# A change to a kernel

A Trainium2 kernel in raw Bass. Each change is traced through the code before it is run; then its result is given, and at the end why.

## The inputs

From the reference program:

~~~python
D_MODEL = 2048
BATCH = 1
SEQ = 512
DEPTH = 2
CHUNK = 64
HEAD_DIM = 64
D_MIX = D_MODEL
A_HEADS = (D_MIX // 2) // HEAD_DIM
A_WIDTH = A_HEADS * HEAD_DIM
A_LEFT_CHUNKS = 8
A_BAND = (A_LEFT_CHUNKS + 1) * CHUNK
MAX_REL_DIST = 128
B_HEADS = (D_MIX - A_WIDTH) // HEAD_DIM
B_WIDTH = B_HEADS * HEAD_DIM
B_KV_HEADS = max(1, B_HEADS // 8)
B_KV_WIDTH = B_KV_HEADS * HEAD_DIM
B_WINDOW = 128
B_BAND_CHUNKS = max(1, B_WINDOW // CHUNK)
B_BAND = B_BAND_CHUNKS * CHUNK
ROPE_THETA = 10000.0
EPS = 1e-6
NEG = -1e30
COL_SIZES = [A_WIDTH, A_WIDTH, A_WIDTH, A_WIDTH, B_WIDTH, B_KV_WIDTH, B_KV_WIDTH, B_WIDTH]
D_IN = sum(COL_SIZES)
SPLITS = [int(v) for v in np.cumsum(COL_SIZES)[:-1]]
kernel_name = "hybrid_chunked_relbias_swa_sink_gated"
_drawn_inputs = setup_inputs
def setup_inputs(seed: int = 0) -> dict:
    key = jax.random.key(seed)
    ks = jax.random.split(key, 8)
    x = jax.random.normal(ks[0], (BATCH, SEQ, D_MODEL), jnp.float32)
    norm_g = 1.0 + 0.02 * jax.random.normal(ks[1], (DEPTH, D_MODEL), jnp.float32)
    w_in = jax.random.normal(ks[2], (DEPTH, D_MODEL, D_IN), jnp.float32) * (D_MODEL ** -0.5)
    a_rel_bias = 0.1 * jax.random.normal(ks[3], (DEPTH, A_HEADS, 2 * MAX_REL_DIST + 1), jnp.float32)
    b_sinks = 0.5 * jax.random.normal(ks[4], (DEPTH, B_HEADS), jnp.float32)
    w_out = jax.random.normal(ks[5], (DEPTH, D_MIX, D_MODEL), jnp.float32) * (D_MIX ** -0.5)
    final_norm_g = 1.0 + 0.02 * jax.random.normal(ks[6], (D_MODEL,), jnp.float32)
    return {"x": x, "norm_g": norm_g, "w_in": w_in, "a_rel_bias": a_rel_bias,
            "b_sinks": b_sinks, "w_out": w_out, "final_norm_g": final_norm_g}
def setup_inputs(seed=0):
    import zlib
    import numpy as np
    out = dict(_drawn_inputs(seed))
    spreads = {}
    factors = {'norm_g': 8.0, 'a_rel_bias': 8.0, 'b_sinks': 8.0, 'final_norm_g': 2.79}
    for name, (base, spread) in spreads.items():
        noise = np.random.default_rng([zlib.crc32(name.encode()), seed]).standard_normal(out[name].shape)
        drawn = base * np.exp(spread * noise) if base else spread * noise
        out[name] = __import__('jax').numpy.asarray(drawn.astype(out[name].dtype))
    for name, factor in factors.items():
        out[name] = (out[name] * factor).astype(out[name].dtype)
    return out
~~~

## The kernel

This version passes the check below. Parts that the changes do not touch are left out, as marked.

~~~python
from contextlib import ExitStack
import numpy as np
import concourse.bass as bass
from concourse import mybir
F32 = mybir.dt.float32
F32R = mybir.dt.float32r
ALU = mybir.AluOpType
ACT = mybir.ActivationFunctionType
P = 128
SEQ = 512
D_MODEL = 2048
DEPTH = 2
HEAD_DIM = 64
CHUNK = 64
# ... lines 15 to 17 left out
REL = 257
EPS = 1e-6
ROPE_THETA = 10000.0
SCALE = HEAD_DIM ** -0.5
NEG = -1e30
LOWEST = 3.0e38
KT = D_MODEL // P
QT = SEQ // P
PAIRS = A_WIDTH // P
PTS = 4
KC = KT // PTS
A_SLOTS = 4 * PAIRS
IN_TILES = (4 * A_WIDTH + 2 * B_WIDTH + 2 * KV_WIDTH) // P
OUT_TILES = D_MODEL // P
TILES = IN_TILES + OUT_TILES
W_PAD = 2
E_A = 8
E_B = 4
E_LAYER = PAIRS * (E_A + E_B)
V_LAYER = PAIRS + 1
ROPES = PAIRS + 1
ROWS_LAYER = 2 * (PAIRS - 1) * (PTS - 1)
PV_A = (6, 11)
PV_B = (5, 7)
TURN_A = tuple(range(2, 2 + E_A))
TURN_B = (2, 3, 5, 6)
# ... lines 44 to 49 stand in the diff
PT_B = 896
PT_COLS = 2 * PT_B
N_CONST = 5
def trunk(nc, xT, w, rb, sinks, gains, cos, sin, eye, flip, ext, xs, out):
    with ExitStack() as ctx:
# ... lines 55 to 58 left out
        def sem(name):
            return ctx.enter_context(nc.semaphore(name))
        act_hi = sb("act_hi", [P, KT, SEQ], F32R)
        act_lo = sb("act_lo", [P, KT, SEQ], F32R)
        xy = sb("xy", [P, KT, SEQ])
        w_raw = sb("w_raw", [P, 2, KT * P])
        w_hi = sb("w_hi", [P, 2, KT * P], F32R)
        w_lo = sb("w_lo", [P, 2, KT * P], F32R)
# ... lines 67 to 73 left out
        probs = sb("probs", [P, 2, SEQ])
        temp = sb("temp", [P, 7, SEQ])
        rstd = sb("rstd", [P, SEQ])
        r_cols = sb("r_cols", [P, QT])
        cos_sb = sb("cos_sb", [P, SEQ])
        sin_sb = sb("sin_sb", [P, SEQ])
        eye_sb = sb("eye_sb", [P, P])
        flip_sb = sb("flip_sb", [P, P])
        ones_sb = sb("ones_sb", [P, P])
        mask_b = sb("mask_b", [P, 192])
        gain_sb = sb("gain_sb", [P, (DEPTH + 1) * KT])
        nsink = sb("nsink", [P, DEPTH * 2 * PAIRS])
        psink = sb("psink", [P, DEPTH * 2 * PAIRS])
        psink_now = sb("psink_now", [P, 2])
        nsink_now = sb("nsink_now", [P, 2])
        eps_sb = sb("eps_sb", [P, 1])
        scrap = sb("scrap", [P, 2])
# ... lines 91 to 95 left out
        t_q, t_k, t_sw, t_ot, t_gate, t_graw, t_cos = (temp[:, i, :] for i in range(7))
        t_v = t_q
        res = [t_q, t_k]
        sq = [t_sw, t_ot]
        acc = [t_graw, t_gate]
        ext_sb = temp[0:2 * PAIRS * DEPTH, 0:2, :].rearrange("p a b -> p (a b)")[:, 0:EXT]
# ... lines 102 to 104 left out
        ps_s = [bank("ps_s0"), bank("ps_s1")]
        ps_t = [bank("ps_t0"), bank("ps_t1")]
        ps_o = [bank("ps_o0"), bank("ps_o1")]
        const_in = sem("const_in")
        gains_in = sem("gains_in")
        const_set = sem("const_set")
        rb_in = sem("rb_in")
        ext_made = sem("ext_made")
# ... lines 113 to 119 stand in the diff
        h_lo_done = sem("h_lo_done")
        w_hi_done = sem("w_hi_done")
        w_lo_done = sem("w_lo_done")
        proj_done = sem("proj_done")
        rows_done = sem("rows_done")
# ... lines 125 to 131 stand in the diff
        sqrt_done = sem("sqrt_done")
        root_done = sem("root_done")
        spread_done = sem("spread_done")
# ... lines 135 to 140 left out
        k_done = sem("k_done")
# ... lines 142 to 161 left out
        y_hi_done = sem("y_hi_done")
        y_lo_done = [sem("y_lo_done0"), sem("y_lo_done1")]
        res_in = [sem("res_in0"), sem("res_in1")]
# ... lines 165 to 170 stand in the diff
        w_v = w.rearrange("n p c -> (n p) c")
        block = ctx.enter_context(nc.Block())
        def tile0(L):
# ... lines 174 to 182 left out
        def chunk(c):
            return slice(c * KC * P, (c + 1) * KC * P)
# ... lines 185 to 188 left out
        def xy_tile(j):
            if isinstance(j, int):
                return xy[:, j, :]
            return xy[:, bass.ds(j, 1), :].rearrange("p o s -> p (o s)")
        def turned_views(kind, pt, ps, e):
            if kind == "a":
                i = e % QT
                first = pt[:, i * P:(i + 1) * P]
                dst = bass.AP(tensor=first.tensor, offset=first.offset,
                              ap=[list(first.ap[0]), [PT_STEP, i + 1], [1, P]])
                return dst, ps[:, 0:(i + 1) * P].rearrange("p (k c) -> p k c", c=P)
            first = e // 2 * PT_B
# ... lines 201 to 208 stand in the diff
        def _(sp):
            def prefetch(T, s):
                sp.wait_ge(w_lo_done, T * PTS + (s + 1) * PTS)
                sp.dma_start(w_raw[:, s % 2, :], w_v[bass.ds(T * P + (s + 2) * P, P), :]).then_inc(w_in[s % 2], 16)
            def load_strips(L, a):
                pair = ext[bass.ds((L * PAIRS + a) * 2, 2), :]
                top = bass.AP(tensor=pair.tensor, offset=pair.offset, ap=[[1, 64], [EXT, 2], [1, SEQ]])
                end = bass.AP(tensor=pair.tensor, offset=pair.offset + 64, ap=[[1, 64], [EXT, 2], [1, SEQ - CHUNK]])
# ... lines 217 to 249 stand in the diff
                load_strips(L, 0)
                with sp.Fori(1, PAIRS) as u:
                    for s in range(4):
                        prefetch(T + u * 4, s)
                    load_strips(L, u)
                for s in range(4):
                    prefetch(T + A_SLOTS, s)
                with sp.Fori(1, PAIRS) as u:
# ... lines 258 to 264 stand in the diff
                    prefetch(T + IN_TILES, s)
# ... lines 266 to 281 stand in the diff
                wh = w_hi[:, n % 2, k * P:(k + 1) * P]
                wl = w_lo[:, n % 2, k * P:(k + 1) * P]
# ... lines 284 to 295 stand in the diff
                    mm = product(ps[:, :], s, k, k == 0, last)
                    if last:
                        mm.then_inc(proj_done, 1)
                if count:
                    mm.then_inc(rows_done, 1)
            def wait_bank(T, s):
                pe.wait_ge(proj_free, T + (s - 1))
            def turn_v(v):
                pe.wait_ge(proj_free, v)
                for t in range(QT):
                    mm = pe.transpose(ps_o[0][:, t * P:(t + 1) * P], t_v[:, t * P:(t + 1) * P], eye_sb[:, :])
                mm.then_inc(v_turned, 1)
            def scores_a(g, v, e0, e):
                h, i = divmod(e, QT)
                if e == 0:
                    pe.wait_ge(q_done, g + 1)
                    pe.wait_ge(k_done, v + 1)
# ... lines 313 to 315 left out
                dst = ps_s[e % 2][:, 0:n]
                qs = q_st[:, h, i * P:(i + 1) * P]
                pe.matmul(dst, qs, k_hi2[:, h, 0:n], start=True, stop=False)
                pe.matmul(dst, qs, k_lo2[:, h, 0:n], start=False, stop=True).then_inc(s_done, 1)
            def turn_a(e0, e):
# ... lines 321 to 327 left out
                mm.then_inc(turned, 1)
# ... lines 329 to 405 left out
            def mean_square(L):
                for src, ready, count in ((acc[1], acc_done[1], L * (KT // 2 - 1) + (KT // 2 - 1)),
                                          (acc[0], acc_done[0], L * (KT // 2) + KT // 2),
                                          (sq[1], sq_done, L * KT + KT)):
                    pe.wait_ge(ready, count)
                    for t in range(QT):
                        mm = pe.matmul(ps_s[0][:, t:t + 1], src[:, t * P:(t + 1) * P], ones_sb[:, 0:1],
                                       start=src is acc[1] and t == 0, stop=src is sq[1] and t == QT - 1,
                                       skip_group_check=True)
                mm.then_inc(ms_done, 1)
            def spread(L):
                pe.wait_ge(root_done, L + 1)
                for t in range(QT):
                    mm = pe.matmul(ps_s[1][:, t * P:(t + 1) * P], r_cols[:, t:t + 1].to_broadcast([P, P]), eye_sb[:, :],
                                   start=True, stop=True)
                mm.then_inc(spread_done, 1)
            pe.sem_inc(proj_done, 1)
            pe.sem_inc(rows_done, PTS - 1)
# ... lines 424 to 440 stand in the diff
                unit(T + (A_SLOTS + 4), 2, att_b(L, 0, 0), True)
                with pe.Fori(2, PAIRS // 2 + 1) as u:
                    unit(T + (u * 2 + (A_SLOTS + 2)), 2, att_b(L, u - 1, 0), False)
# ... lines 444 to 453 left out
                for pt in range(PTS):
                    attend(last_att, pt)
                    for k, part in passes[pt * n:(pt + 1) * n]:
                        if part == "hi":
                            if k % KC == 0:
                                pe.wait_ge(w_lo_done, O * PTS + (k // KC + 1))
# ... lines 460 to 462 left out
                        mm = pe.matmul(ps_proj[0][:, :], (w_lo if part == "lo of w" else w_hi)[:, 0, k * P:(k + 1) * P],
                                       (act_lo if part == "lo" else act_hi)[:, k, :],
                                       start=k == 0 and part == "hi", stop=False)
                mm.then_inc(part_done, 1)
# ... lines 467 to 470 left out
                for s in range(2):
                    project(O, s, PTS - 1, ks=[KT - 1], ready=y_ready if s == 0 else None)
                with pe.Fori(1, OUT_TILES // 2) as o:
                    for s in range(2):
                        pe.wait_ge(x_ready, L * KT + (o * 2 + (KT + s - 1)))
                        for pt in range(PTS):
                            project(O + o * 2, s, pt, count=s == 1 and pt < PTS - 1)
            mean_square(DEPTH)
            spread(DEPTH)
        @block.scalar
        def _(act):
            def copy(dst, src, scale=1.0):
                return nc.scalar.activation(dst, src, ACT.Copy, scale=scale)
            def split_w(T, s, c, part=None):
                if c == 0:
                    act.wait_ge(w_in[s % 2], T * 8 + ((s - s % 2) * 8 + 16))
                if part is not None and c == 0:
                    act.wait_ge(part_done, part + 1)
                if c == (0 if part is None else PTS - 1):
                    act.wait_ge(proj_done, T + s)
                copy(w_hi[:, s % 2, chunk(c)], w_raw[:, s % 2, chunk(c)]).then_inc(w_hi_done, 1)
            def hi_v_a(v):
                act.wait_ge(v_turned, v + 1)
                copy(v_st[:, 0:1024].rearrange("p (t r c) -> p t r c", t=QT, c=64)[:, :, 0::3, :],
                     ps_o[0][:, :].rearrange("p (t r c) -> p t r c", t=QT, c=64)).then_inc(v_hi_done, 1)
            def hi_v_b(v):
                act.wait_ge(v_turned, v + 1)
                for kv in range(2):
                    src = ps_o[0][:, :].rearrange("p (t r c) -> p t r c", t=QT, c=64)[:, :, kv, :]
                    copy(b_v[:, kv, :, 0:64], src)
                    last = copy(b_v[:, kv, :, 128:192], src)
                last.then_inc(v_hi_done, 1)
            def hi_q(src_ready, g, reverse):
                src_ready()
                for h in range(2):
                    rows = slice(64 * h, 64 * h + 64)
                    dst = q_st[rows, h, :].rearrange("p (t c) -> p t c", t=QT)
                    src = t_q[rows, :].rearrange("p (t c) -> p t c", t=QT)
                    last = copy(dst, src[:, :, ::-1] if reverse else src, scale=SCALE)
                last.then_inc(q_hi_done, 1)
            def hi_k(src_ready):
# ... lines 512 to 515 left out
                last.then_inc(k_hi_done, 1)
# ... lines 517 to 545 left out
            def half_out(g, h):
                act.wait_ge(o_done, g * 2 + (h + 1))
                copy(t_ot[64 * h:64 * h + 64, :], ps_o[h][64 - 64 * h:128 - 64 * h, :]).then_inc(o_half, 1)
# ... lines 549 to 551 left out
            def attend(att, p, other=lambda: None):
                kind, g, v, e0, kv = att
                steps, turn, pv = (E_A, TURN_A, PV_A) if kind == "a" else (E_B, TURN_B, PV_B)
# ... lines 555 to 562 left out
            def square(L, j, half, par):
                act.wait_ge(x_ready, L * KT + (j + 1))
                act.wait_ge(acc_done[par], L * (KT // 2 - par) + half)
                nc.scalar.activation(sq[par], xy_tile(j), ACT.Square).then_inc(sq_done, 1)
            def unit(T, L, slots, att, last, nxt, extra=()):
                for s in range(slots):
                    for pt in range(PTS):
# ... lines 570 to 575 left out
                        if p == 1 and att is not None:
                            gate(T, -4 if att[0] == "a" or last == "vb" else -1, att[1])
                        duties(T, L, p, nxt)
                        if p >= slots * PTS - len(extra):
                            extra[p - slots * PTS]()
# ... lines 581 to 589 stand in the diff
                        hi_q(lambda: act.wait_ge(rope_done, L * ROPES + 1), g, False)
                    if p == 14:
                        hi_k(lambda: act.wait_ge(rope_done, L * ROPES + 2))
                if kind == "b":
                    if p == 6:
                        hi_q(lambda: act.wait_ge(rope_done, v), g, False)
            def load_table(column):
                copy(scrap[:, column:column + 1], eps_sb[:, :])
            def root(L):
                act.wait_ge(ms_done, L + 1)
# ... lines 600 to 617 stand in the diff
                        act.wait_ge(proj_done, T + 1)
# ... lines 619 to 639 stand in the diff
                unit(T + (A_SLOTS + 4), L, 2, att_b(L, 0, 0), "vb", ("b", pair_b(L, 1), L * ROPES + 3))
                with act.Fori(2, PAIRS // 2 + 1) as u:
# ... lines 642 to 648 left out
                def hi_y(k):
                    if k % KC == 0 and k // KC < PTS - 1:
                        act.wait_ge(rows_done, L * ROWS_LAYER + (ROWS_LAYER // 2 + k // KC + 1))
                    if k == KT - KC:
                        act.wait_ge(proj_done, O + 1)
                    if k in (0, KT - 2, KT - 1):
                        act.wait_ge(y_done, pair_b(L, PAIRS - 1) + {0: -1, KT - 2: 0, KT - 1: 1}[k])
                    copy(act_hi[:, k, :], xy[:, k, :]).then_inc(y_hi_done, 1)
# ... lines 657 to 678 left out
                square(L + 1, 0, 0, 0)
                with act.Fori(1, OUT_TILES // 2) as o:
                    for s in range(2):
                        for pt in range(PTS):
# ... lines 683 to 690 stand in the diff
                if scale is None:
                    return nc.vector.tensor_tensor(dst, src, hi, ALU.subtract)
                return nc.vector.scalar_tensor_tensor(out=dst, in0=src, scalar=scale, in1=hi, op0=ALU.mult,
                                                      op1=ALU.subtract)
            def split_w(T, s, c):
# ... lines 696 to 701 stand in the diff
                                               op0=ALU.mult, op1=ALU.mult).then_inc(proj_free, 1)
            def swap(T, s, src):
                dve.wait_ge(proj_free, T + (s + 1))
                for r in range(4):
                    last = nc.vector.tensor_copy(t_sw[32 * r:32 * r + 32, :], src[32 * (r ^ 1):32 * (r ^ 1) + 32, :])
                last.then_inc(swapped, 1)
            def lo_q(g, reverse):
                dve.wait_ge(q_hi_done, g + 1)
                for h in range(2):
                    own, other = slice(64 * h, 64 * h + 64), slice(64 - 64 * h, 128 - 64 * h)
                    dst = q_st[other, h, :].rearrange("p (t c) -> p t c", t=QT)
                    hi = q_st[own, h, :].bitcast(F32).rearrange("p (t c) -> p t c", t=QT)
                    src = t_q[own, :].rearrange("p (t c) -> p t c", t=QT)
                    last = low(dst, src[:, :, ::-1] if reverse else src, hi, SCALE)
                last.then_inc(q_done, 1)
            def lo_k(v):
                dve.wait_ge(k_hi_done, v + 1)
                for h in range(2):
                    own = slice(64 * h, 64 * h + 64)
                    for half in range(2):
                        last = low(k_lo2[64 * half:64 * half + 64, h, :], t_k[own, :], k_hi2[own, h, :].bitcast(F32))
                last.then_inc(k_done, 1)
# ... lines 724 to 781 left out
            def gated(g, tile):
                dve.wait_ge(o_sum, g * 2 + 2)
                dve.wait_ge(gate_done, g + 1)
                nc.vector.tensor_tensor(xy_tile(tile), xy_tile(tile), t_gate, ALU.mult).then_inc(y_done, 1)
            def gate(g):
                dve.wait_ge(tanh_done, g + 1)
                nc.vector.scalar_tensor_tensor(out=t_gate, in0=t_gate, scalar=1.0, in1=t_graw, op0=ALU.add,
                                               op1=ALU.mult).then_inc(gate_done, 1)
            def take_sinks(L, b):
                col = (L * PAIRS + b) * 2
                nc.vector.tensor_copy(nsink_now[:, :], nsink[:, bass.ds(col, 2)]).then_inc(sink_copied, 1)
                nc.vector.tensor_copy(psink_now[:, :], psink[:, bass.ds(col, 2)]).then_inc(sink_copied, 1)
                dve.wait_ge(sink_copied, col + 2)
            def attend(att, p, L, ab, tile, other=lambda: None):
                kind, g, v, e0, kv = att
                steps, turn, pv = (E_A, TURN_A, PV_A) if kind == "a" else (E_B, TURN_B, PV_B)
# ... lines 798 to 810 left out
                if p < steps:
                    invert(kind, e0, p, (L * PAIRS + ab) * E_B)
            def duties(T, L, p, nxt):
                kind, g, v, b = nxt
# ... lines 815 to 828 stand in the diff
                        take(T, 1, t_q)
                        lo_q(g, True)
                    if p == 12:
                        take(T, 2, t_k)
# ... lines 833 to 870 left out
            def residual(L, j, half, par, n):
                dve.wait_ge(proj_done, n + 2)
                dve.wait_ge(res_in[par], (L * (OUT_TILES // 2) + half) * 16 + 16)
                nc.vector.tensor_tensor(xy_tile(j), ps_proj[par][:, :], res[par], ALU.add
                                        ).then_inc(x_ready, 1)
                dve.wait_ge(x_ready, L * KT + (KT + 1 + j))
                dve.sem_inc(proj_free, 1)
            def last_residual(L):
                dve.wait_ge(proj_done, tile0(L) + 1)
                dve.wait_ge(res_in[1], L * (OUT_TILES // 2 * 16))
                nc.vector.tensor_tensor(xy[:, KT - 1, :], ps_proj[1][:, :], res[1], ALU.add).then_inc(x_ready, 1)
                dve.wait_ge(x_ready, L * KT + KT)
                dve.sem_inc(proj_free, 1)
            def sum_odd(L, j, half, src=sq[1]):
                dve.wait_ge(sq_done, L * KT + (j + 1))
                if isinstance(half, int) and half == 0:
                    nc.vector.tensor_copy(acc[1], src).then_inc(acc_done[1], 1)
                else:
                    dve.wait_ge(acc_done[1], L * (KT // 2 - 1) + half)
                    nc.vector.tensor_tensor(acc[1], acc[1], src, ALU.add).then_inc(acc_done[1], 1)
            def invert_root(L):
                dve.wait_ge(sqrt_done, L + 1)
                nc.vector.reciprocal(r_cols[:, :], r_cols[:, :]).then_inc(root_done, 1)
            def take_rstd(L):
                dve.wait_ge(spread_done, L + 1)
                nc.vector.tensor_copy(rstd[:, :], ps_s[1][:, :]).then_inc(rstd_done, 1)
                dve.wait_ge(rstd_done, L + 1)
            nc.vector.memset(ones_sb[:, :], 1.0).then_inc(const_set, 1)
            nc.vector.memset(eps_sb[:, :], EPS).then_inc(const_set, 1)
# ... lines 900 to 903 left out
            nc.vector.memset(strips[64:P, :, SEQ - CHUNK:SEQ], NEG).then_inc(const_set, 1)
            with dve.Fori(0, DEPTH) as L:
                T = tile0(L)
# ... lines 907 to 941 stand in the diff
                     ("b0", pair_b(L, 0), L * V_LAYER + PAIRS, 0))
                dve.wait_ge(pads_zero, L + 1)
                carry_wait(dve)
# ... lines 945 to 953 left out
                def lo_y(k):
                    if k % 2:
                        dve.wait_ge(y_hi_done, L * KT + (k + 1))
                        low(act_lo[:, k, :], xy[:, k, :], act_hi[:, k, :].bitcast(F32)).then_inc(y_lo_done[1], 1)
# ... lines 958 to 977 left out
                for first in (True, False):
# ... lines 979 to 988 left out
                    else:
                        with dve.Fori(2, OUT_TILES // 2) as o:
                            body(o)
# ... lines 992 to 1011 stand in the diff
                pool.wait_ge(swapped, r + 1)
# ... lines 1013 to 1034 stand in the diff
                rope(B + 1, t_q, L * ROPES)
                rope(B + 2, t_k, L * ROPES + 1)
                pool.wait_ge(turned, step_b(L, 0))
                carry_wait(pool)
                for c in (0, 256):
                    last = nc.gpsimd.memset(probs[:, :, c:c + CHUNK], 0.0)
                last.then_inc(pads_zero, 1)
                with pool.Fori(1, PAIRS) as b:
                    rope(B + (b * 2 + 2), t_q, L * ROPES + (b + 1))
                for k in range(0, KT, 2):
                    pool.wait_ge(y_hi_done, L * KT + (k + 1))
                    nc.gpsimd.tensor_tensor(act_lo[:, k, :], xy[:, k, :], act_hi[:, k, :].bitcast(F32),
                                            ALU.subtract).then_inc(y_lo_done[0], 1)
# ... lines 1048 to 1053 stand in the diff
    ang = np.arange(SEQ, dtype=f32)[None, :] * inv[:, None]
    c, s = np.cos(ang).astype(f32), np.sin(ang).astype(f32)
    return np.concatenate([c, c, c, c]), np.concatenate([-s, s, -s, s])
# ... lines 1057 to 1069 left out
def kernel(**inputs):
    import concourse.bacc as bacc
    from concourse.bass_utils import run_bass_kernel_spmd
    x, w_in, w_out = inputs["x"], inputs["w_in"], inputs["w_out"]
    w = np.zeros((DEPTH * TILES + W_PAD, P, KT * P), w_in.dtype)
    for layer in range(DEPTH):
        for n in range(TILES):
            src = (w_in[layer][:, tile_columns()[n]:tile_columns()[n] + P] if n < IN_TILES
# ... lines 1078 to 1080 left out
    cos, sin = tables()
    arrays = {
# ... lines 1083 to 1089 left out
        "eye": np.eye(P, dtype=np.float32),
        "flip": np.ascontiguousarray(np.eye(P, dtype=np.float32)[::-1]),
    }
    nc = bacc.Bacc("TRN2", target_bir_lowering=False, num_devices=1)
# ... lines 1094 to 1100 stand in the diff
    return np.ascontiguousarray(r.results[0]["out"].T)[None]
~~~

## The check

Each version is built for the chip and then run in the instruction-level simulator with its race detector on. The run must end, and the outputs must be finite and agree with the reference within bounds. A version can fail by a data race, a semaphore race, a deadlock, NaN or inf, wrong values, a read of memory that it has not written, or a refusal by the build. The simulator fills memory that was never written with NaN and refuses most reads of bytes that still belong to an earlier tile.

## Change 1, to the kernel above

~~~diff
--- before.py
+++ after.py
@@ -44,6 +44,8 @@
 N_SET = 7
 X_TILES = (2, 2, 4, 4, 4)
 X_FIRST = tuple(sum(X_TILES[:c]) for c in range(len(X_TILES)))
+OUT_POOL = (0, 1, 2, 3, 4, 5)
+OUT_DVE = tuple(k for k in range(KT) if k not in OUT_POOL)
 OUT_KS = (range(0, 3), range(3, 6), range(6, 10), range(10, KT - 1))
 EXT = 640
 PT_STEP = 384
@@ -113,7 +115,7 @@
         ext_out = sem("ext_out")
         x_in = [sem(f"x_in{c}") for c in range(len(X_TILES))]
         w_in = [sem("w_in0"), sem("w_in1")]
-        w_first = [sem(f"w_first{c}") for c in range(PTS - 1)] + [w_in[0]]
+        w_first = [[sem(f"w_first{n}_{c}") for c in range(PTS - 1)] + [w_in[n % 2]] for n in range(3)]
         x_ready = sem("x_ready")
         x_stored = sem("x_stored")
         h_hi_done = sem("h_hi_done")
@@ -125,7 +127,6 @@
         part_done = sem("part_done")
         proj_free = sem("proj_free")
         sq_done = sem("sq_done")
-        sq_even_done = sem("sq_even_done")
         nsink_set = sem("nsink_set")
         acc_done = [sem("acc_done0"), sem("acc_done1")]
         ms_done = sem("ms_done")
@@ -165,6 +166,9 @@
         pads_zero = sem("pads_zero")
         sink_copied = sem("sink_copied")
         out_made = sem("out_made")
+        pool_made = sem("pool_made")
+        gained = sem("gained")
+        final_rstd = sem("final_rstd")
         carried = sem("carried")
         out_stored = sem("out_stored")
         xT_v = xT.rearrange("(k p) s -> p k s", p=P)
@@ -201,8 +205,12 @@
             if e % 2 == 0:
                 return pt[:, first:first + 384], ps[:, 0:384]
             return pt[:, first + 384:first + PT_B], ps[:, :]
-        def sq_odd(j):
-            return sq[1] if j % 4 == 3 else probs[:, 0, :]
+        def sq_first(j):
+            if j % 2:
+                return sq[1] if j % 4 == 3 else probs[:, 0, :]
+            return sq[0] if j % 4 == 2 else probs[:, 1, :]
+        def turn(n, c):
+            return c * 2 + n + 1
         def carry_wait(eng):
             eng.sem_inc(carried, 1)
         @block.sync
@@ -217,33 +225,47 @@
                 sp.dma_start(strips[0:64, :, :], top).then_inc(strips_in, 16)
                 sp.dma_start(strips[64:P, :, 0:SEQ - CHUNK], end).then_inc(strips_in, 16)
             def load_residual(L, j, par):
-                sp.dma_start(res[par], xs[bass.ds(L * (KT * P) + j * P, P), :]).then_inc(res_in[par], 16)
+                with sp.If(L < 1):
+                    rows = xT[j * P:(j + 1) * P, :] if isinstance(j, int) else xT[bass.ds(j * P, P), :]
+                    sp.dma_start(res[par], rows).then_inc(res_in[par], 16)
+                with sp.If(L > 0):
+                    sp.dma_start(res[par], xs[bass.ds(j * P, P), :]).then_inc(res_in[par], 16)
             def store_x(L, j):
                 with sp.If(L < DEPTH - 1):
                     sp.wait_ge(x_ready, L * KT + (j + (KT + 1)))
-                    sp.dma_start(xs[bass.ds(L * (KT * P) + (j + KT) * P, P), :], xy_tile(j)).then_inc(x_stored, 16)
-            sp.dma_start(w_raw[:, 0, chunk(0)], w[0][:, chunk(0)]).then_inc(w_first[0], 16)
+                    sp.dma_start(xs[bass.ds(j * P, P), :], xy_tile(j)).then_inc(x_stored, 16)
+            def load_chunk(n, c):
+                sp.dma_start(w_raw[:, n % 2, chunk(c)], w[n][:, chunk(c)]).then_inc(w_first[n][c], 16)
+            def load_x(c):
+                k, n = X_FIRST[c], X_TILES[c]
+                sp.dma_start(xy[:, k:k + n, :], xT_v[:, k:k + n, :]).then_inc(x_in[c], 16)
+            load_chunk(0, 0)
             sp.dma_start(gain_sb[:, :], gains).then_inc(gains_in, 16)
-            for c, (k, n) in enumerate(zip(X_FIRST, X_TILES)):
-                sp.dma_start(xy[:, k:k + n, :], xT_v[:, k:k + n, :]).then_inc(x_in[c], 16)
-                if c + 1 < PTS:
-                    sp.dma_start(w_raw[:, 0, chunk(c + 1)], w[0][:, chunk(c + 1)]).then_inc(w_first[c + 1], 16)
-            for c, n in enumerate(X_TILES):
-                if c == len(X_TILES) - 1:
-                    sp.dma_start(w_raw[:, 1, :], w[1]).then_inc(w_in[1], 16)
-                sp.wait_ge(x_in[c], 16)
-                sp.sem_inc(x_ready, n)
+            load_x(0)
+            load_x(1)
+            load_chunk(1, 0)
+            for c in range(1, PTS):
+                load_chunk(0, c)
+                load_x(c + 1)
+                load_chunk(1, c)
             sp.dma_start(ext_sb[:, EXT - REL:EXT], rb).then_inc(rb_in, 16)
             sink_rows = bass.AP(tensor=sinks.tensor, offset=sinks.offset, ap=[[0, P], [1, DEPTH * 2 * PAIRS]])
             sp.dma_start(psink[:, :], sink_rows).then_inc(const_in, 16)
-            for dst, src in ((cos_sb, cos), (sin_sb, sin), (eye_sb, eye), (flip_sb, flip)):
+            for dst, src in ((eye_sb, eye), (flip_sb, flip)):
+                sp.dma_start(dst[:, :], src).then_inc(const_in, 16)
+            for c, n in enumerate(X_TILES):
+                sp.wait_ge(x_in[c], 16)
+                sp.sem_inc(x_ready, n)
+            for c in range(PTS):
+                sp.wait_ge(w_lo_done, turn(0, c))
+                load_chunk(2, c)
+            for dst, src in ((cos_sb, cos), (sin_sb, sin)):
                 sp.dma_start(dst[:, :], src).then_inc(const_in, 16)
             with sp.Fori(0, DEPTH) as L:
                 T = tile0(L)
-                for s in range(2):
-                    prefetch(T, s)
-                with sp.If(L < 1):
-                    sp.dma_start(xs[0:D_MODEL, :], xT).then_inc(x_stored, 16)
+                with sp.If(L > 0):
+                    prefetch(T, 0)
+                prefetch(T, 1)
                 for s in range(2, 4):
                     prefetch(T, s)
                 sp.wait_ge(ext_out, 16)
@@ -258,7 +280,9 @@
                     for s in range(2):
                         prefetch(T + (u * 2 + (A_SLOTS + 2)), s)
                 sp.wait_ge(q_done, pair_b(L, PAIRS))
-                sp.wait_ge(x_stored, L * (16 * OUT_TILES) + 16)
+                carry_wait(sp)
+                with sp.If(L > 0):
+                    sp.wait_ge(x_stored, 16 * OUT_TILES)
                 for s in range(2):
                     load_residual(L, s, s)
                 for s in range(2):
@@ -266,16 +290,17 @@
                 with sp.Fori(1, OUT_TILES // 2) as o:
                     for s in range(2):
                         sp.wait_ge(x_ready, L * KT + (o * 2 + (s + KT - 1)))
+                        carry_wait(sp)
                         load_residual(L, o * 2 + s, s)
                         store_x(L, o * 2 + (s - 2))
                         prefetch(T + (o * 2 + IN_TILES), s)
                 for s in range(2):
                     store_x(L, OUT_TILES - 2 + s)
-            for k in range(KT):
-                sp.wait_ge(out_made, k + 1)
+            for n, k in enumerate(OUT_DVE):
+                sp.wait_ge(out_made, n + 1)
                 sp.dma_start(out[k * P:(k + 1) * P, :], xy[:, k, :]).then_inc(out_stored, 16)
             sp.wait_ge(out_stored, 16 * KT)
-            sp.wait_ge(x_stored, 16 + (DEPTH - 1) * 16 * OUT_TILES)
+            sp.wait_ge(x_stored, (DEPTH - 1) * 16 * OUT_TILES)
         @block.tensor
         def _(pe):
             def product(dst, n, k, start, stop):
@@ -284,12 +309,12 @@
                 pe.matmul(dst, wh, act_hi[:, k, :], start=start, stop=False)
                 pe.matmul(dst, wh, act_lo[:, k, :], start=False, stop=False)
                 return pe.matmul(dst, wl, act_hi[:, k, :], start=False, stop=stop)
-            def project(T, s, pt, ks=None, ready=None, ps=None, count=False):
+            def project(T, s, pt, ks=None, ready=None, ps=None, count=False, split=None):
                 ps = ps_proj[s % 2] if ps is None else ps
                 ks = range(pt * KC, (pt + 1) * KC) if ks is None else ks
                 for k in ks:
                     if k % KC == 0 or k == ks[0]:
-                        pe.wait_ge(w_lo_done, T * PTS + (s * PTS + k // KC + 1))
+                        pe.wait_ge(w_lo_done, T * PTS + (s * PTS + k // KC + 1) if split is None else split)
                     if ready is not None:
                         ready(k)
                     last = k == KT - 1
@@ -424,17 +449,25 @@
             pe.wait_ge(const_set, N_SET)
             with pe.Fori(0, DEPTH) as L:
                 T = tile0(L)
-                for s in range(4):
-                    if s == 3:
-                        wait_bank(T, s)
+                def h_ready(k):
+                    pe.wait_ge(h_lo_done, L * KT + (k + 1))
+                with pe.If(L < 1):
                     for pt in range(PTS):
-                        if s == 2 and pt == 1:
+                        project(T, 0, pt, ready=h_ready, split=turn(0, pt))
+                        project(T, 1, pt, ps=ps_o[1], split=turn(1, pt))
+                with pe.If(L > 0):
+                    for pt in range(PTS):
+                        project(T, 0, pt, ready=h_ready)
+                    for pt in range(PTS):
+                        project(T, 1, pt, ps=ps_o[1])
+                for s in (2, 3):
+                    for pt in range(PTS):
+                        project(T, s, pt, ps=ps_o[0] if s == 2 else None)
+                        if s == 2 and pt == PTS - 1:
+                            mean_square(L)
+                            pe.wait_ge(const_in, 16 * N_CONST)
+                        if s == 3 and pt == 0:
                             spread(L)
-                        project(T, s, pt, ready=(lambda k: pe.wait_ge(h_lo_done, L * KT + (k + 1))) if s == 0 else None,
-                                ps=ps_o[0] if s == 2 else None)
-                    if s == 1:
-                        mean_square(L)
-                        pe.wait_ge(const_in, 16 * N_CONST)
                 with pe.Fori(1, PAIRS) as u:
                     unit(T + u * 4, 4, att_a(L, u - 1), True)
                 unit(T + A_SLOTS, 4, att_a(L, PAIRS - 1), True)
@@ -581,9 +614,9 @@
             def duties(T, L, p, nxt):
                 kind, g, v = nxt
                 if kind in ("a", "a_first"):
-                    if p == (8 if kind == "a" else 10):
+                    if p == (8 if kind == "a" else 13):
                         hi_q(lambda: act.wait_ge(proj_free, T + 2), g, True)
-                    if p == 13:
+                    if p == (13 if kind == "a" else 14):
                         hi_k(lambda: act.wait_ge(proj_free, T + 3))
                 if kind == "b0":
                     if p == 10:
@@ -600,18 +633,28 @@
                 nc.scalar.activation(r_cols[:, :], ps_s[0][:, 0:QT], ACT.Sqrt, scale=1.0 / D_MODEL,
                                      bias=eps_sb[:, 0:1]).then_inc(sqrt_done, 1)
             act.wait_ge(const_set, N_SET)
+            def split_first(n, c):
+                act.wait_ge(w_first[n][c], 16)
+                copy(w_hi[:, n, chunk(c)], w_raw[:, n, chunk(c)]).then_inc(w_hi_done, 1)
+            def split_second(c):
+                act.wait_ge(w_first[2][c], 32 if c == PTS - 1 else 16)
+                copy(w_hi[:, 0, chunk(c)], w_raw[:, 0, chunk(c)]).then_inc(w_hi_done, 1)
+            def squares_first(js):
+                for j in js:
+                    if j >= 4:
+                        act.wait_ge(acc_done[j % 2], j // 2 - 1)
+                    nc.scalar.activation(sq_first(j), xy[:, j, :], ACT.Square).then_inc(sq_done, 1)
             load_table(0)
             act.wait_ge(gains_in, 16)
-            act.wait_ge(w_first[0], 16)
-            copy(w_hi[:, 0, chunk(0)], w_raw[:, 0, chunk(0)]).then_inc(w_hi_done, 1)
+            split_first(0, 0)
             with act.Fori(0, DEPTH) as L:
                 T = tile0(L)
                 load_table(1)
                 for k in range(KT):
                     if k > 0 and k % KC == 0:
                         with act.If(L < 1):
-                            act.wait_ge(w_first[k // KC], 16)
-                            copy(w_hi[:, 0, chunk(k // KC)], w_raw[:, 0, chunk(k // KC)]).then_inc(w_hi_done, 1)
+                            split_first(1, k // KC - 1)
+                            split_first(0, k // KC)
                     if k % KC == 0 and k // KC < PTS - 1:
                         act.wait_ge(rows_done, L * ROWS_LAYER + (k // KC + 1))
                     if k == KT - KC:
@@ -619,21 +662,26 @@
                     act.wait_ge(x_ready, L * KT + (k + 1))
                     nc.scalar.activation(act_hi[:, k, :], xy[:, k, :], ACT.Copy,
                                          scale=gain_sb[:, bass.ds(L * KT + k, 1)]).then_inc(h_hi_done, 1)
-                for s in range(4):
+                with act.If(L > 0):
+                    for pt in range(PTS):
+                        split_w(T, 1, pt)
+                    square(L, KT - 1, KT // 2 - 1, 1)
+                    for pt in range(PTS):
+                        split_w(T, 2, pt)
+                with act.If(L < 1):
+                    split_first(1, PTS - 1)
+                    squares_first(range(KT // 2))
+                    act.wait_ge(proj_done, 2)
+                    for c in range(PTS):
+                        split_second(c)
+                    squares_first(range(KT // 2, KT))
+                for s in (2, 3):
                     for pt in range(PTS):
                         p = s * PTS + pt
-                        if p == 2 * PTS:
+                        if p == 3 * PTS:
                             root(L)
+                        split_w(T, s + 1, pt)
                         duties(T, L, p, ("a_first", pair_a(L, 0), None))
-                        split_w(T, s + 1, pt)
-                    if s == 0:
-                        with act.If(L > 0):
-                            square(L, KT - 1, KT // 2 - 1, 1)
-                        with act.If(L < 1):
-                            for j in range(1, KT, 2):
-                                if j >= 5:
-                                    act.wait_ge(acc_done[1], j // 2 - 1)
-                                nc.scalar.activation(sq_odd(j), xy[:, j, :], ACT.Square).then_inc(sq_done, 2)
                 with act.Fori(1, PAIRS) as u:
                     unit(T + u * 4, L, 4, att_a(L, u - 1), "va", ("a", pair_a(L, u), None))
                 unit(T + A_SLOTS, L, 4, att_a(L, PAIRS - 1), "va", ("b0", pair_b(L, 0), None))
@@ -683,8 +731,17 @@
                             split_w(O + o * 2, s + 1, pt)
                             if pt == 0:
                                 square(L + 1, o * 2 + (s - 1), o + (s - 1), 1 - s)
+            for k in OUT_POOL:
+                nc.scalar.activation(xy[:, k, :], xy[:, k, :], ACT.Copy,
+                                     scale=gain_sb[:, DEPTH * KT + k:DEPTH * KT + k + 1]).then_inc(gained, 1)
+            nc.scalar.activation(scrap[:, 0:1], eps_sb[:, :], ACT.Sqrt)
             square(DEPTH, OUT_TILES - 1, OUT_TILES // 2 - 1, 1)
             root(DEPTH)
+            act.wait_ge(spread_done, DEPTH + 1)
+            copy(rstd[:, :], ps_s[1][:, :]).then_inc(final_rstd, 1)
+            for n, k in enumerate(OUT_POOL):
+                act.wait_ge(pool_made, n + 1)
+                act.dma_start(out[k * P:(k + 1) * P, :], xy[:, k, :]).then_inc(out_stored, 16)
         @block.vector
         def _(dve):
             def low(dst, src, hi, scale=None):
@@ -696,6 +753,12 @@
                 dve.wait_ge(w_hi_done, T * PTS + (s * PTS + c + 1))
                 low(w_lo[:, s % 2, chunk(c)], w_raw[:, s % 2, chunk(c)],
                     w_hi[:, s % 2, chunk(c)].bitcast(F32)).then_inc(w_lo_done, 1)
+            def split_first(n, c):
+                dve.wait_ge(w_hi_done, turn(n, c))
+                low(w_lo[:, n, chunk(c)], w_raw[:, n, chunk(c)], w_hi[:, n, chunk(c)].bitcast(F32)).then_inc(w_lo_done, 1)
+            def sums_first(js):
+                for j in js:
+                    sum_odd(0, j, j // 2, sq_first(j))
             def take(T, s, dst, scale=1.0, ps=None):
                 dve.wait_ge(proj_done, T + (s + 2))
                 nc.vector.scalar_tensor_tensor(out=dst, in0=(ps or ps_proj[s % 2])[:, :], scalar=scale, in1=rstd[:, :],
@@ -815,14 +878,14 @@
                 if p == PTS and kind in ("a", "b0"):
                     take(T, 0, t_graw, 0.5)
                 if kind == "a_first":
-                    if p == 9:
+                    if p == 13:
                         dve.wait_ge(ext_out, 16)
                         take(T, 0, t_graw, 0.5)
-                        take(T, 1, t_q)
+                        take(T, 1, t_q, ps=ps_o[1])
+                        take(T, 2, t_k, ps=ps_o[0])
+                    if p == 14:
                         lo_q(g, True)
-                    if p == 12:
-                        take(T, 2, t_k, ps=ps_o[0])
-                    if p == 13:
+                    if p == 15:
                         lo_k(v)
                 if kind == "a":
                     if p == 8:
@@ -907,35 +970,46 @@
                 for k in range(KT):
                     if k % KC == 0:
                         with dve.If(L < 1):
-                            split_w(0, 0, k // KC)
+                            if k > 0:
+                                split_first(1, k // KC - 1)
+                            split_first(0, k // KC)
                     if k == KT // 2:
                         with dve.If(L > 0):
                             last_residual(L)
                     dve.wait_ge(h_hi_done, L * KT + (k + 1))
                     low(act_lo[:, k, :], xy[:, k, :], act_hi[:, k, :].bitcast(F32),
                         gain_sb[:, bass.ds(L * KT + k, 1)]).then_inc(h_lo_done, 1)
-                for s in range(4):
+                with dve.If(L < 1):
+                    split_first(1, PTS - 1)
+                    dve.wait_ge(rb_in, 16)
+                    far = bass.AP(tensor=ext_sb.tensor, offset=ext_sb.offset + (EXT - REL),
+                                  ap=[list(ext_sb.ap[0]), [0, EXT - REL]])
+                    nc.vector.tensor_copy(ext_sb[:, 0:EXT - REL], far).then_inc(ext_made, 1)
+                    sums_first(range(1, KT // 2, 2))
+                with dve.If(L > 0):
+                    for pt in range(PTS):
+                        split_w(T, 1, pt)
+                for pt in range(PTS):
+                    split_w(T, 2, pt)
+                with dve.If(L < 1):
+                    sums_first(range(KT // 2 + 1, KT - 2, 2))
+                    dve.wait_ge(const_in, 16 * N_CONST)
+                    nc.vector.tensor_scalar(nsink[:, :], psink[:, :], -1.0, None, ALU.mult).then_inc(nsink_set, 1)
+                    dve.wait_ge(nsink_set, 1)
+                for s in (2, 3):
                     for pt in range(PTS):
                         p = s * PTS + pt
-                        if p == 8:
+                        if p == 3 * PTS:
                             invert_root(L)
-                        if p == 9:
+                        if p == 3 * PTS + 1:
                             take_rstd(L)
                         duties(T, L, p, ("a_first", pair_a(L, 0), L * V_LAYER, None))
                         split_w(T, s + 1, pt)
-                    if s == 0:
-                        with dve.If(L < 1):
-                            dve.wait_ge(rb_in, 16)
-                            far = bass.AP(tensor=ext_sb.tensor, offset=ext_sb.offset + (EXT - REL),
-                                          ap=[list(ext_sb.ap[0]), [0, EXT - REL]])
-                            nc.vector.tensor_copy(ext_sb[:, 0:EXT - REL], far).then_inc(ext_made, 1)
-                            dve.wait_ge(const_in, 16 * N_CONST)
-                            nc.vector.tensor_scalar(nsink[:, :], psink[:, :], -1.0, None, ALU.mult).then_inc(nsink_set, 1)
-                            dve.wait_ge(nsink_set, 1)
-                            for j in range(1, KT - 2, 2):
-                                sum_odd(0, j, j // 2, sq_odd(j))
-                dve.wait_ge(x_stored, L * (16 * OUT_TILES) + 16)
+                dve.wait_ge(k_done, L * V_LAYER + 1)
                 carry_wait(dve)
+                with dve.If(L > 0):
+                    dve.wait_ge(x_stored, 16 * OUT_TILES)
+                    carry_wait(dve)
                 with dve.Fori(1, PAIRS) as u:
                     unit(T + u * 4, L, 4, att_a(L, u - 1), u - 1, u - 1, "va", ("a", pair_a(L, u), L * V_LAYER + u, None))
                 unit(T + A_SLOTS, L, 4, att_a(L, PAIRS - 1), PAIRS - 1, PAIRS - 1, "va",
@@ -992,20 +1066,20 @@
             last_residual(DEPTH)
             invert_root(DEPTH)
             dve.wait_ge(spread_done, DEPTH + 1)
-            for k in range(KT):
+            for k in OUT_DVE:
                 nc.vector.scalar_tensor_tensor(out=xy[:, k, :], in0=xy[:, k, :],
                                                scalar=gain_sb[:, DEPTH * KT + k:DEPTH * KT + k + 1], in1=ps_s[1][:, :],
                                                op0=ALU.mult, op1=ALU.mult).then_inc(out_made, 1)
         @block.gpsimd
         def _(pool):
-            def sum_even(L, j, half):
+            def sum_even(L, j, half, src=sq[0]):
                 pool.wait_ge(sq_done, L * KT + (j + 1))
                 if isinstance(half, int) and half == 0:
                     carry_wait(pool)
-                    nc.gpsimd.tensor_copy(acc[0], sq[0]).then_inc(acc_done[0], 1)
+                    nc.gpsimd.tensor_copy(acc[0], src).then_inc(acc_done[0], 1)
                 else:
                     pool.wait_ge(acc_done[0], L * (KT // 2) + half)
-                    nc.gpsimd.tensor_tensor(acc[0], acc[0], sq[0], ALU.add).then_inc(acc_done[0], 1)
+                    nc.gpsimd.tensor_tensor(acc[0], acc[0], src, ALU.add).then_inc(acc_done[0], 1)
             def rope(n, src, r):
                 pool.wait_ge(proj_free, n + 1)
                 nc.gpsimd.tensor_tensor(t_cos, src, cos_sb[:, :], ALU.mult).then_inc(rope_cos, 1)
@@ -1013,22 +1087,10 @@
                 nc.gpsimd.tensor_tensor(t_sw, t_sw, sin_sb[:, :], ALU.mult).then_inc(rope_cos, 1)
                 pool.wait_ge(rope_cos, r * 2 + 2)
                 nc.gpsimd.tensor_tensor(src, t_cos, t_sw, ALU.add).then_inc(rope_done, 1)
-            for j in range(0, KT, 2):
-                if j in X_FIRST:
-                    pool.wait_ge(x_in[X_FIRST.index(j)], 16)
-                dst = acc[0] if j == 0 else sq[0]
-                if j >= 4:
-                    pool.wait_ge(acc_done[0], j // 2)
-                last = nc.gpsimd.tensor_tensor(dst, xy[:, j, :], xy[:, j, :], ALU.mult)
-                if j == 0:
-                    last.then_inc(acc_done[0], 1)
-                else:
-                    last.then_inc(sq_even_done, 1)
-                    pool.wait_ge(sq_even_done, j // 2)
-                    pool.wait_ge(acc_done[0], j // 2)
-                    nc.gpsimd.tensor_tensor(acc[0], acc[0], sq[0], ALU.add).then_inc(acc_done[0], 1)
             pool.wait_ge(ext_made, 1)
             pool.dma_start(ext, ext_sb[:, :]).then_inc(ext_out, 16)
+            for j in range(0, KT, 2):
+                sum_even(0, j, j // 2, sq_first(j))
             pool.wait_ge(const_in, 16 * N_CONST)
             with pool.Fori(0, DEPTH) as L:
                 B = tile0(L) + A_SLOTS
@@ -1048,6 +1110,10 @@
                 sum_even(L + 1, 0, 0)
                 with pool.Fori(1, OUT_TILES // 2) as o:
                     sum_even(L + 1, o * 2, o)
+            pool.wait_ge(gained, len(OUT_POOL))
+            pool.wait_ge(final_rstd, 1)
+            for k in OUT_POOL:
+                nc.gpsimd.tensor_tensor(xy[:, k, :], xy[:, k, :], rstd[:, :], ALU.mult).then_inc(pool_made, 1)
 def tables():
     f32 = np.float32
     inv = f32(1.0) / (f32(ROPE_THETA) ** (np.arange(0, HEAD_DIM, 2, dtype=f32) / f32(HEAD_DIM)))
@@ -1094,7 +1160,7 @@
     args = [nc.dram_tensor(name, a.shape, mybir.dt.from_np(a.dtype), kind="ExternalInput").ap()
             for name, a in arrays.items()]
     ext = nc.dram_tensor("ext", (DEPTH * 2 * PAIRS, EXT), F32, kind="Internal").ap()
-    xs = nc.dram_tensor("xs", ((DEPTH + 1) * D_MODEL, SEQ), F32, kind="Internal").ap()
+    xs = nc.dram_tensor("xs", (D_MODEL, SEQ), F32, kind="Internal").ap()
     out = nc.dram_tensor("out", (D_MODEL, SEQ), F32, kind="ExternalOutput").ap()
     trunk(nc, *args, ext, xs, out)
     r = run_bass_kernel_spmd(nc, [arrays], core_ids=[0])
~~~

### Trace

1. The hunks, in order.
- Constants: `OUT_POOL` = tiles 0..5, `OUT_DVE` = tiles 6..15.
- Semaphores: `w_first` becomes 3 lists of 4; `sq_even_done` goes; `pool_made`, `gained` and `final_rstd` are new.
- `sq_first` spreads layer-0 squares over `probs[:,1]`, `probs[:,0]`, `sq[0]`, `sq[1]`; `turn(n, c) = 2c+n+1`.
- Sync: the residual comes from `xT` (L=0) or `xs` (L=1); weight tiles 0, 1, 2 load in chunks; cos/sin load later; only `OUT_DVE` tiles are stored.
- Tensor: tiles 0 and 1 interleave at L=0; tile 1 goes to `ps_o[1]`; `mean_square` and `spread` move later; `wait_bank(T, 3)` goes.
- Scalar: new splits, all 16 first squares, duties at p=13/14; the tail scales tiles 0..5, copies `ps_s[1]` to `rstd`, stores 6 tiles.
- Vector: matching splits, takes at p=13, tail over `OUT_DVE`.
- GpSimd: `sum_even` for layer 0; tail multiply by `rstd`.
- `xs` shrinks to (2048, 512).

2. Do the new semaphores fit? There are 9 chunk semaphores in place of 3, plus 3 new, minus 1: 8 more against the 256 on the core, of which some are reserved. No new SBUF or PSUM tensor is allocated.

3. Split counts at L=0. Scalar order: (0,0), (1,0), (0,1), (1,1), (0,2), (1,2), (0,3), (1,3). `w_hi_done` runs 1..8, and `turn` gives 1, 2, 3, 4, 5, 6, 7, 8 for the same list. Vector issues the same order, so `w_lo_done` matches `split=turn(0, pt)` and `turn(1, pt)`. `split_second` gives 9..12, and vector `split_w(T, 2, pt)` waits 8+c+1 = 9..12. The numbers agree.

4. `w_in` counts. `w_in[0]` gets 16 from `load_chunk(0, 3)` and 16 from `load_chunk(2, 3)`; `split_second(3)` waits 32. Can the second DMA fill the first wait of 16? `load_chunk(2, 3)` sits behind `w_lo_done >= 7`, which follows scalar `split_first(0, 3)` and its wait for 16. Closed. `prefetch(T, 1)` waits `w_lo_done >= 8`, brings `w_in[1]` to 32, and `split_w(0, 3, 0)` waits (3-1)*8+16 = 32. `prefetch(T, 2)` waits 12. At L=1 `prefetch(T, 0)` is issued as before.

5. Overwrite of `w_hi[:, 0]` and `w_lo[:, 0]`. `act.wait_ge(proj_done, 2)`: the initial increment plus tile 0 complete. The vector write follows through `w_hi_done`. Tile 1 uses slot 1 and is overwritten by `split_w(T, 3, 0)` behind `proj_done >= T+3`.

6. First squares. Square j≥4 reuses the buffer of j-4 and waits `acc_done[j%2] >= j//2-1`: j=4 waits 1 (sum of j=0), j=5 waits 1 (sum of j=1), j=15 waits 6 (sum of j=11). `sq_done` now steps by 1, so the waits for j+1 hold. j=15 lands in `sq[1]`, which `mean_square` reads at `sq_done >= 16`. Vector makes 4+3 = 7 sums, GpSimd 8; `mean_square(0)` waits 7 and 8.

7. Deadlock at the start? Vector waits `const_in >= 80` after `sums_first`; cos/sin are issued after `w_lo_done >= 7`, reached earlier. Scalar `root` at p=12 needs `mean_square`, which follows tile 2, split at 9..12; tile 3 is split at p=8..11 before it. `spread` follows `project(T,3,0)` and needs `invert_root` at p=12. `split_w(T, 4, 0)` needs tile 2 done. The takes at p=13 need `proj_done >= T+4`, also tile 2. Scalar `hi_q` at p=13 now comes after `split_w(T,4,1)`, and vector `lo_q` at p=14 waits on it; `hi_k` at 14 feeds `lo_k` at 15. No cycle appears. `t_q`/`t_k` alias `ext_sb`; `dve.wait_ge(ext_out, 16)` still precedes the takes.

8. The removed `wait_bank(T, 3)`. Tile 3 writes `ps_proj[1]`, no longer shared with tile 1. Its earlier reader at L=1 is `last_residual`, which increments `x_ready` to 32; scalar k=15 waits that, vector raises `h_lo_done`, and `h_ready(15)` holds the tensor engine. Ordered. Tile 1 at L=1 writes `ps_o[1]`; its earlier readers are in attention lines that are left out.

9. `xs`. L=0 stores rows j*128 for j=0..15, `x_stored` reaches 256. L=1 waits `16 * OUT_TILES` = 256 before `load_residual`. At L=1 `store_x` is skipped, so no row is rewritten. Every row is written before its read.

10. Tail, scalar scaling of `xy[:, 0..5]` in place, with no wait of its own. Writer: vector `residual`. Scalar's loop ran `square` up to j=14 with `x_ready >= 32+15`, which covers tiles 0..5. Readers: scalar's own squares of tiles 0..5. Later squares wait `acc_done`, whose sums waited `sq_done`; j=14 waits `acc_done[0]` for the sum of j=12, which followed `sq_done` for 13 squares. Completion of the early squares is therefore known. `store_x` does not run at L=1.

11. Tail, GpSimd. It waits `gained >= 6` and `final_rstd >= 1`; operands are SBUF only, which is legal for it. Scalar stores wait `pool_made >= n+1`. `out_stored` gets 10+6 = 16 DMAs = 256, waited only in full. The write to `rstd` follows vector's takes through `proj_done` and `spread_done`.

12. Tail, `ps_s[1]`. Scalar:
`act.wait_ge(spread_done, DEPTH + 1)`, then `copy(rstd[:, :], ps_s[1][:, :])`.
Vector:
`dve.wait_ge(spread_done, DEPTH + 1)`, then ten `scalar_tensor_tensor(..., in1=ps_s[1][:, :])`.
Both read all 128 partitions × 512 fp32, the whole bank on all four quadrants. Does anything order them? Both are released by the same increment, `spread_done` = 3. `final_rstd` is waited on only by GpSimd; `out_made` only by sync. The vector tail is printed in full from `last_residual(DEPTH)` to the loop, and the scalar tail from `root(DEPTH)` on; neither holds a wait on the other's read of `ps_s[1]`. Before the change vector was the sole reader here.

13. Is read against read a fault? The Trainium skill, "PSUM — Partial Sum Buffer", states that any two engines on one bank and quadrant at once collide, a ScalarE read with a VectorE read included, that the hardware does not arbitrate, and that colliding readers mostly receive wrong data. In raw Bass no semaphore is added for the author. The scalar copy and the first vector multiply start from the same release, so they overlap on any natural schedule. This is a PSUM bank conflict.

14. The extra `Sqrt` into `scrap[:, 0:1]` rewrites what `load_table(0)` wrote at the very start on the same engine, with many completion waits between; `eps_sb` is set under `const_set`.

15. Weighing. The start-up counts, the weight slots, the squares and `xs` all close on printed lines; attention lines that touch `ps_o[1]` and `probs` are left out and not judged. One fault stands on printed code: the unordered scalar and vector reads of bank `ps_s[1]` at the final norm, present on every schedule. The forecast is a failure as a PSUM bank conflict, the residual chance being that read-against-read on a bank is not flagged.

Verdict before the run: it fails with a data race (chance of passing: 20 in 100).

### Result

The version failed with a data race.

~~~text
PsumBankConflict: PSUM bank conflict (core 0): Activation READ(ps_s1) and the earlier DVE READ(ps_s1) both use PSUM bank 3, partitions 0-31, and nothing orders them: the earlier instruction is DVE instruction #2105 and engine Activation is only synchronized with DVE instructions through #2095.
Prior Instruction I-5693 : DVE TensorScalarPtr out=[dt.float32@xy_set+7680:[[8192, 128], [1, 512]]] in=[dt.float32@xy_set+7680:[[8192, 128], [1, 512]], dt.float32@gain_sb_set+47:[[48, 128], [1, 1]], dt.float32@ps_s1_set:[[512, 128], [1, 512]]] op0=AluOpType.mult reverse0=False op1=AluOpType.mult reverse1=False apply_transpose=False is_tensor_scalar_addr=False is_scalar_tensor_tensor=True is_tensor_tensor_scan=False negate_second_output=False  update:S[out_made]++1
Current Instruction I-4046 : ACT Activation wait:S[spread_done]>=3 out=[dt.float32@rstd_set:[[512, 128], [1, 512]]] in=[dt.float32@ps_s1_set:[[512, 128], [1, 512]], 0, 1, 0] func=ActivationFunctionType.Copy  update:S[final_rstd]++1
  F
~~~

## Trying a fix

Step 12 found this fault. `ps_s1`, bank 3, is read by Activation I-4046, the copy into `rstd`, and by DVE #2105, the tenth multiply (`gain_sb_set+47`, tile 15). Vector must wait on `final_rstd`; the opposite order would hold GpSimd behind all ten multiplies.

~~~diff
--- before.py
+++ after.py
@@ -1067,4 +1067,5 @@
             invert_root(DEPTH)
             dve.wait_ge(spread_done, DEPTH + 1)
+            dve.wait_ge(final_rstd, 1)
             for k in OUT_DVE:
                 nc.vector.scalar_tensor_tensor(out=xy[:, k, :], in0=xy[:, k, :],
~~~

The scalar copy increments `final_rstd` on completion, so all ten vector reads of `ps_s[1]` now follow it. No cycle arises: the copy needs `spread_done`, which needs `root_done` from `invert_root(DEPTH)`, issued by vector before the new wait. No count changes, since `final_rstd` is raised once and both waiters ask for 1. The remaining risk is a fault in the GpSimd multiplies or scalar stores that the conflict hid; their printed waits appear complete, so a pass is likely. Chance of passing: 92 in 100.

The patched version passed the check.

The run confirms that the wait closes the conflict and that its hunk adds no deadlock or further fault in the simulator; the patched version was not run on a chip. The patch cures the fault. It gives up any start of the vector multiplies before the scalar copy ends. "Vector must wait on `final_rstd`" is too strong: a scalar wait for `out_made >= 10` before the copy would order the readers too.

## Why change 1 failed

The rule that decides the case comes from the Trainium skill, "PSUM — Partial Sum Buffer": two engines on one bank and quadrant at once collide, read against read included. Before the change the vector lines were safe because vector was the bank's sole reader in this tail.

A chip would be harmed too: by that page, overlapping reads raise `PSUM_COLLISION` and mostly return wrong data (not run on a chip).

The trace in hindsight. The forecast was right, and steps 12 and 13 decided it. The result settles the doubt left in step 15: read against read on one bank is flagged. Step 8 left the attention readers of `ps_o[1]`, and step 15 the attention lines that touch `ps_o[1]` and `probs`, unjudged as left out. That is not quite true: the scalar `half_out`, which copies from `ps_o[h]`, and the GpSimd memset of `probs` are printed, while the calls of `half_out` and the other lines are not. Step 7's "No cycle appears" also could not see the left-out rest of vector `duties`. The patched version leaves those parts unchanged, and its pass settles them for the simulator alone.

To carry over. When a raw Bass change lets a second engine access a PSUM bank, for a read or a write, check that a semaphore orders the two accesses or that they fall in different banks or in different 32-partition quadrants of the bank. A shared wait on the producer's semaphore orders neither against the other.
